# A change to a kernel

A Trainium2 kernel in raw Bass. Each change is traced through the code before it is run; then its result is given, and at the end why.

## The inputs

From the reference program:

~~~python
D_MODEL = 1024
BATCH = 1
SEQ = 256
DEPTH = 1
GRID_W = 64
CTX_LEN = 256
HEAD_DIM = 64
GLA_WIDTH = D_MODEL // 4
RWKV_WIDTH = D_MODEL // 4
SSD_WIDTH = D_MODEL - GLA_WIDTH - RWKV_WIDTH
GLA_HEADS = GLA_WIDTH // HEAD_DIM
GLA_DV = HEAD_DIM
GLA_DK = HEAD_DIM // 2
GLA_KEY_WIDTH = GLA_HEADS * GLA_DK
GLA_GATE_RANK = 16
GLA_GATE_TAU = 16.0
GLA_CHUNK = 16
RWKV_HEADS = RWKV_WIDTH // HEAD_DIM
RWKV_N = HEAD_DIM
RWKV_DECAY_RANK = 32
RWKV_A_RANK = 32
RWKV_GATE_RANK = 64
RWKV_DECAY_SCALE = 0.606531
RWKV_LN_EPS = 64e-5
SSD_HEADS = SSD_WIDTH // HEAD_DIM
SSD_P = HEAD_DIM
SSD_N = 128
SSD_GROUPS = 2
SSD_CONV = 4
SSD_CHUNK = 64
N_EXPERTS = 32
TOP_K = 4
D_FF = D_MODEL
SWIGLU_LIMIT = 7.0
SWIGLU_ALPHA = 1.702
NORM_EPS = 1e-6
GLA_COLS = 2 * GLA_KEY_WIDTH + 2 * GLA_WIDTH + 2 * GLA_GATE_RANK
RWKV_COLS = 3 * RWKV_WIDTH + 2 * RWKV_DECAY_RANK + RWKV_A_RANK + RWKV_GATE_RANK
SSD_XBC = SSD_WIDTH + 2 * SSD_GROUPS * SSD_N
IN_COLS = GLA_COLS + RWKV_COLS + SSD_COLS
~~~

The reference program's inputs, by name, type and shape:

~~~text
x: float32 [1, 256, 1024]
c: float32 [1, 1024]
ctx: float32 [1, 256, 1024]
c_ctx: float32 [1024]
w_ada: float32 [1, 1024, 6144]
b_ada: float32 [1, 6144]
norm1_g: float32 [1, 1024]
norm2_g: float32 [1, 1024]
w_in: float32 [1, 1024, 3280]
gla_gate_w: float32 [1, 2, 16, 128]
gla_gate_b: float32 [1, 2, 128]
gla_norm_g: float32 [1, 4, 64]
rw_mu: float32 [1, 2, 928]
rw_w0: float32 [1, 2, 256]
rw_w2: float32 [1, 2, 32, 256]
rw_a0: float32 [1, 256]
rw_a2: float32 [1, 32, 256]
rw_g2: float32 [1, 64, 256]
rw_kk: float32 [1, 256]
rw_ka: float32 [1, 256]
rw_rk: float32 [1, 4, 64]
rw_lnx_g: float32 [1, 4, 64]
rw_lnx_b: float32 [1, 4, 64]
ssd_conv_w: float32 [1, 4, 1024]
ssd_conv_b: float32 [1, 1024]
ssd_dt_bias: float32 [1, 2, 8]
ssd_a_log: float32 [1, 2, 8]
ssd_d: float32 [1, 8]
ssd_norm_g: float32 [1, 512]
w_out: float32 [1, 1024, 1024]
router_w: float32 [1, 1024, 32]
router_b: float32 [1, 32]
moe_w_gu: float32 [1, 32, 1024, 2048]
moe_b_gu: float32 [1, 32, 2048]
moe_w_down: float32 [1, 32, 1024, 1024]
moe_b_down: float32 [1, 32, 1024]
final_norm_g: float32 [1024]
~~~

## The kernel

This version passes the check below. Parts that the changes do not touch are left out, as marked.

~~~python
from contextlib import ExitStack
import concourse.bass as bass
import numpy as np
from concourse import mybir
from concourse.alu_op_type import AluOpType as ALU
F32 = mybir.dt.float32
I32 = mybir.dt.int32
ACT = mybir.ActivationFunctionType
P = 128
D, L, NT = 1024, 256, 512
KD = D // P
GRID_W = 64
DECAY = 0.606531
E, TOPK, FF, SLOTS = 32, 4, 1024, 64
LOWEST = -3.0e38
EXTRA = L * TOPK // SLOTS
WORDS = 53152
RING = 8
# ... lines 19 to 33 left out
def constants():
    u, t = np.arange(P)[:, None], np.arange(P)[None, :]
    same = u // 64 == t // 64
# ... lines 37 to 46 left out
    last[:, 65] = (np.arange(P) // E + 1) * SLOTS
# ... lines 48 to 58 left out
        self.full, self.free, self.at = full, free, {}
# ... lines 60 to 68 left out
        g, _, before, _ = self.at[name]
# ... lines 70 to 79 left out
        g, _, before, _ = self.at[name]
        eng.wait_ge(self.free[g], before + parts)
    def emptied(self, eng, name):
        g, _, _, after = self.at[name]
# ... lines 84 to 108 left out
    at = {}
# ... lines 110 to 121 left out
DOUBLINGS = 6
# ... lines 123 to 141 left out
def rwkv_round_table():
    t = []
    def both(name, bank, parts=1):
# ... lines 145 to 147 left out
    def prepare(s, part):
        if part == 0:
            both(f"cu{s}", upper)
        if part == 1:
            both(f"ab{s}", lower)
        if part == 2:
            both(f"ak{s}", lower)
        if part == 3:
            both(f"bk{s}", lower)
            both(f"at{s}", upper)
        if part == 4:
            both(f"bv{s}", lower)
    def conclude(s, part):
        if part == 0:
            both(f"qg{s}", lower)
        if part == 1:
            both(f"mt{s}", lower)
        if part == 2:
            both(f"nv{s}", lower)
        if part == 3 and s > 0:
            both(f"rs{2 * s}", lower)
        if part == 4 and s < 3:
            both(f"rs{2 * s + 1}", lower)
        if part == 5 and s >= 2:
            both(f"ol{s}", lower)
    for part in range(4):
        prepare(0, part)
    for s in range(4):
# ... lines 176 to 180 left out
        if s:
            for part in range(5):
                conclude(s - 1, part)
# ... lines 184 to 189 left out
    for part in (0, 1, 2, 3, 5):
        conclude(3, part)
    t.append(("ro", 0, 1))
    return t
def hybrid_block(nc, a):
    with ExitStack() as ctx:
        sem = lambda name: ctx.enter_context(nc.semaphore(name))
        arena = ctx.enter_context(nc.sbuf_tensor("arena", [P, WORDS], F32))
        ints = ctx.enter_context(nc.sbuf_tensor("ints", [P, 2 * EXTRA + 8], I32))
        PS = ctx.enter_context(nc.psum_tensor("PS", [P, 8, 512], F32))
# ... lines 200 to 291 left out
        PLAIN, TURNED, SERIES = 0, 1, 2
# ... lines 293 to 311 left out
        over = lambda first, n: Area(first.offset, first.offset + n)
# ... lines 313 to 328 left out
        hg = mb_.take(2, KD, 2 * SLOTS)
        h2k, bgrow = ma.take(2, D), ma.take(FF)
        bdn, m5r, fgr = bgrow, hg[:, 1].rearrange("p k t -> p (k t)"), held[1][:, 0:D]
        this_e = ma.take(SLOTS)
# ... lines 333 to 339 left out
        after = lambda first, n: Area(first.offset, first.offset + n)
        masks = Area(C_TXB * P, C_IOTA * P)
        m5h, glu, lin, sgm = (masks.take(512) for _ in range(4))
        biases = after(w0b, 768)
        act_, selw = biases.take(512), biases.take(2, 2, SLOTS)
        factors = after(W2A, 1024)
        ye, actT = factors.take(512), factors.take(4, 2, SLOTS)
        rows = after(csil, 768)
        SW, sel = rows.take(2, L), rows.take(2, 2 * SLOTS)
        gT = after(rtw, 256).take(L)
        small_masks = after(C[:, C_SMALL, :], 256)
        rt1, rt2 = small_masks.take(2, E), small_masks.take(2, E)
        left = small_masks.take(2, E + 4)
        BD = slice(64, 64 + E)
        rtwA = lin[:, 0:KD * E].rearrange("p (k e) -> p k e", k=KD)
        r2 = small[:, 46:48]
        partial = glu[:, 0:L]
        msk3 = act_[:, 0:192].rearrange("p (a b) -> p a b", a=2)
        by_half = small[:, 53:57]
        ring_start = first_blocks + [slots[0], slots[2], slots[4]] + [xT.rearrange("p k t -> p (k t)"), after_cat]
        ring = [arena[:, ap.offset:ap.offset + 4096] for ap in ring_start] + held
        result = ring[0][:, 0:2 * D].rearrange("p (a b) -> p a b", a=2)
        full = [sem(f"pair_full{g}") for g in range(5)]
        free = [sem(f"pair_free{g}") for g in range(5)]
        R = Rounds(round_table(), full, free)
        bank_full = [sem(f"bank_full{g}") for g in range(8)]
        bank_free = [sem(f"bank_free{g}") for g in range(8)]
        Q = Rounds(rwkv_round_table(), bank_full, bank_free)
        named = lambda names: [sem(n) for n in names.split()]
        ident_in = sem("ident_in")
        consts_in, params_in, x_in, mats_in, xT_in = named("consts_in params_in x_in mats_in xT_in")
        late_in, hg_part = sem("late_in"), sem("hg_part")
        zeroed = sem("zeroed")
        slot_full = {s: sem(f"slot_full{s}") for s in (0, 1, 2, 3, 4, 5, 12, 13)}
        ring_full = [sem(f"ring_full{r}") for r in range(RING + 2)]
        ring_free = [sem(f"ring_free{r}") for r in range(RING + 2)]
        slot_free = {s: sem(f"slot_free{s}") for s in (0, 1, 2, 3, 4, 5, 12, 13)}
        vec_step, act_step, moe_vec = named("vec_step act_step moe_vec")
        pool_step, kk_norm, shift_init = named("pool_step kk_norm shift_init")
        silu_c, squares1, var1, root_ready, diag_ready, mod_ready = named("silu_c squares1 var1 root_ready diag_ready mod_ready")
        conv_init, conv_silu = named("conv_init conv_silu")
        h_by_vec, h_by_act = named("h_by_vec h_by_act")
        dt_abs, dt_exp, dt_ready, ctx_w, xw_ready = named("dt_abs dt_exp dt_ready ctx_w xw_ready")
        E_ready, w_ready, ssq_ready, sn_std = named("E_ready w_ready ssq_ready sn_std")
        gz_abs, gz_exp, g_ready, gkw_ready, qi_exp, qi_ready = named("gz_abs gz_exp g_ready gkw_ready qi_exp qi_ready")
        lv_arg, lv_exp, lk_ready, level_half, gsq_ready, gn_std, gla_done = named("lv_arg lv_exp lk_ready level_half gsq_ready gn_std gla_done")
        rw_tanh, rz_sig, lw_ready, kk_sq, rw_pre, gate_sig = named(
            "rw_tanh rz_sig lw_ready kk_sq rw_pre gate_sig")
        rw_in, squares_ready, cat_ready, ssd_done = named("rw_in squares_ready cat_ready ssd_done")
        block_parts, out_parts = named("block_parts out_parts")
        first_out, half_by_token, sums_ready = named("first_out half_by_token sums_ready")
        hats_ready, diag_set, series_set = named("hats_ready diag_set series_set")
        rows_ready, = named("rows_ready")
        rt_max, rt_exp, mask_ready, gates_ready, onehot_ready = named("rt_max rt_exp mask_ready gates_ready onehot_ready")
        sel_ready, selw_ready, gathered, hg_ready, glu_ready, sig_ready, act_ready = named(
# ... lines 395 to 401 stand in the diff
                return PS[:, 7, 0:min(n, 512)]
            return PS[:, 2 * g:2 * g + 2, :].rearrange("p a b -> p (a b)")[:, 0:n]
        def bank_of(name):
            return PS[:, 2 * R.group(name) + 1, :]
        def o_of(h):
            return h % 2 * 2 + h // 2
        def bank(name, n=512):
            return PS[:, Q.group(name), 0:n]
        def kept(j):
            return slice(PLAIN, SERIES + 1) if j < DOUBLINGS - 2 else slice(PLAIN, SERIES + 1, 2) if j == DOUBLINGS - 2 else slice(SERIES, SERIES + 1)
        def doubled(name, u, j):
            return PS[:, Q.group(name) + u, 0:384].rearrange("p (m x t) -> p m x t", m=2, x=3)[:, :, kept(j), :]
        def banks(name, n):
            b = Q.group(name)
            return PS[:, b:b + 2, 0:n].rearrange("p b (c y) -> p b c y", c=2)
        def small_mask(i, *shape):
            m = C[:, C_SMALL:C_SMALL + 3, :].rearrange("p a b -> p (a b)")[:, 64 * i:64 * i + 64]
            for _ in shape:
                m = m.unsqueeze(1)
            return m.to_broadcast([P, *shape, 64])
        def tile_of(s, d):
            return TILE_ORDER[d][s]
        def tile_cols(s, d):
            return slice(tile_of(s, d) * P, tile_of(s, d) * P + P)
        def lat_cols(s, d):
            return slice((tile_of(s, d) - 2) * P, (tile_of(s, d) - 1) * P)
        def state(d, i):
            return Nv[d][:, d, :, :] if i == 1 else Sh[d][:, i - 2, :, :]
        def chunk_of(i, d):
            return i % 2 if d == 0 else 1 - i % 2
        def Cb(i, n=1):
            return C[:, i:i + n, :].rearrange("p a b -> p (a b)")
        loads = [(s, 2, "ada", 2 * m) for m, s in enumerate((0, 2, 4, 12))]
        def streamed(kind, n):
            return (2 * ((n + 1) % 2), 2, "in", n) if kind == "in" else (4 + n % 2, 1, "ada", n)
        used, n_ada = [], 8
        for g, names in enumerate(W_GROUPS):
            for name in names:
                for j in range(len(PROJ[name])):
                    if name == names[-1] and j == len(PROJ[name]) - 1:
                        used.append(("in", g))
                    for _ in range(ADA_LOAD_AFTER.get((name, j), 0)):
                        used.append(("ada", n_ada))
                        n_ada += 1
        loads += [streamed(kind, n) for kind, n in (("in", 0), ("ada", 8), ("in", 1), ("ada", 9))]
        loads += [streamed(kind, n + 2) for kind, n in used if n + 2 < (len(W_GROUPS) if kind == "in" else 24)]
        loads += [(2 + n, 1, "out", n) for n in range(4)]
        base = [0] * 14
        holder = [None] * 14
        place, before = {}, {}
        for s, width, kind, n in loads:
            before[kind, n] = sorted({h for h in holder[s:s + width] if h})
            base[s] += 1
# ... lines 455 to 467 left out
        def ring_at(m, i, s, past=False):
            q = PER * i + s
            r, used = q % RING, q // RING
            here = isinstance(m, int) and m == AHEAD
            if here and q in (4, 5):
                return RING + q - 4, 0
            if r in (4, 5) and (here or past):
                used -= 1
            return r, m * 3 + used
# ... lines 477 to 480 left out
        def _(sp):
# ... lines 482 to 484 left out
            def load_ada(n):
                s = place["ada", n][0]
                slot_wait("ada", n)
                if n < 8:
                    first = arena[:, slots[s].offset:slots[s].offset + 4096]
                    sp.dma_start(first, a["ada_first"][n // 2].rearrange("p k c -> p (k c)")).then_inc(slot_full[s], 16)
# ... lines 491 to 509 left out
            def load_slot(r, e, s):
                src = gu_k[bass.ds(e, 1), s, :, :] if s < 4 else dn_k[bass.ds(e, 1), s - 4, :, :]
                sp.dma_start(ring[r], src.rearrange("a p c -> p (a c)")).then_inc(ring_full[r], 16)
            def load_part(r, e, s, x):
                at = slice(512 * x, 512 * x + 512)
                src = gu_k[bass.ds(e, 1), s, :, :].rearrange("a p c -> p (a c)")[:, at]
                sp.dma_start(ring[r][:, at], src).then_inc(ring_full[r] if x == 7 else block_parts, 16)
# ... lines 517 to 544 left out
            for x in range(2):
                sp.dma_start(bgrow[32 * x:32 * x + E, :], a["moe_b_gu"][0, :, FF * x:FF * x + FF]).then_inc(late_in, 16)
# ... lines 547 to 555 left out
            for q in range(RING, PER * GROUP):
                r, used = q % RING, q // RING
                sp.wait_ge(ring_free[r], used)
                load_slot(r, q // PER, q % PER)
            def load_group(m, past=False):
                for i in range(GROUP):
                    for s in range(PER):
                        r, used = ring_at(m, i, s, past)
                        if r < RING:
                            sp.wait_ge(ring_free[r], used)
# ... lines 566 to 573 left out
            with sp.If(extra > 0):
                with sp.Fori(0, extra) as j:
                    e = sp.value_load(ints[0:1, bass.ds(j + 8, 1)], min_val=0, max_val=E - 1)
                    for s in range(PER):
                        r, used = extra_at(j, s)
                        sp.wait_ge(ring_free[r], used)
                        load_slot(r, e, s)
            for i in range(2):
                sp.wait_ge(out_ready, i + 1)
                sp.dma_start(a["out"][0, i * P:(i + 1) * P, :], result[:, i, :]).then_inc(out_done, 16)
            sp.wait_ge(out_done, 32)
# ... lines 585 to 644 left out
        def _(act):
# ... lines 646 to 873 left out
            for half in range(2):
                for t in range(2):
# ... lines 876 to 880 left out
                    act.activation(h2k[:, t, at], pair(f"xk{t}")[:, at], ACT.Square, scale=D ** -0.5,
                                   accum_out=by_half[:, 2 * half + t:2 * half + t + 1]).then_inc(sums_ready, 1)
# ... lines 883 to 899 left out
            def copy_gathered(half, count, buffer, bank):
                act.wait_ge(gathered, count)
                for j in range(4):
                    k = 4 * half + j
                    ins = act.activation(hg[:, buffer, k, :], PS[:, bank, P * j:P * j + P], ACT.Identity,
# ... lines 905 to 914 left out
            def copy_selT(n, buffer):
                act.wait_ge(selT_done, n + 1)
                act.copy(SW[:, buffer, :], PS[:, 3, 0:L]).then_inc(sw_ready, 1)
            def expert(m, i, gathers):
# ... lines 919 to 922 left out
                copy_actT(n, 0, PS[:, 3, 0:256])
                if gathers:
                    copy_gathered(i % 2, n + 3, (i // 2 + 1) % 2, 2)
                copy_actT(n, 1, PS[:, 0, 0:256])
            def extra_expert(j):
                n = j + E
                act.wait_ge(gathered, j + (E + 1))
                for k in range(KD):
                    ins = act.activation(hg[:, 1, k // 2, SLOTS * (k % 2):SLOTS * (k % 2) + SLOTS], PS[:, 2, SLOTS * k:SLOTS * k + SLOTS], ACT.Identity,
# ... lines 932 to 938 left out
                copy_actT(n, 0, PS[:, 3, 0:256])
                copy_actT(n, 1, PS[:, 0, 0:256])
# ... lines 941 to 956 left out
            for i in range(2):
                act.wait_ge(scattered, i + 1)
                act.activation(h2k[:, i, :], PS[:, 4 + 2 * i:6 + 2 * i, :].rearrange("p a b -> p (a b)"), ACT.Square, scale=D ** -0.5,
                               accum_out=small[:, 16 + i:17 + i]).then_inc(f_sq, 1)
                act.wait_ge(f_sq, i + 1)
# ... lines 962 to 978 left out
        def _(dve):
# ... lines 980 to 1342 left out
            def outputs_out(s):
                for d in range(2):
# ... lines 1345 to 1348 left out
                    y = PS[:, Q.group(name):Q.group(name) + 2, 0:256].rearrange("p b (x c t) -> p b x c t", x=2, c=2)
# ... lines 1350 to 1434 left out
            R.arrived(dve, "rt")
            R.drained("rt", dve.tensor_copy(partial, pair("rt", L)))
            dve.wait_ge(sums_ready, 4)
            dve.scalar_tensor_tensor(out=r2, in0=by_half[:, 0:2], scalar=EPS, in1=by_half[:, 2:4], op0=ALU.add, op1=ALU.add).then_inc(sums_ready, 1)
            dve.wait_ge(root_ready, 3)
            run(dve.reciprocal(r2, r2))
            R.arrived(dve, "rs")
            for t in range(2):
                ins = dve.scalar_tensor_tensor(out=lgt[:, t, :], in0=pair("rs")[:, E * t:E * t + E], scalar=r2[:, t:t + 1], in1=router_row,
                                               op0=ALU.mult, op1=ALU.add)
                if t == 0:
                    step(ins)
            R.drained("rs", ins)
            R.emptied(dve, "rs")
            for i in range(2):
                step(dve.max(top8[:, i, :], lgt[:, i, :]))
            settle()
            step(dve.memset(top8[:, :, TOPK:8], LOWEST))
            bce = lambda c: c.to_broadcast([P, 2, E])
            dve.tensor_tensor(rt1, lgt, bce(top8[:, :, 0:1]), ALU.subtract).then_inc(rt_max, 1)
            settle()
            for i in range(2):
                step(dve.match_replace(out=left[:, i, :], in_to_replace=top8[:, i, :], in_values=wide[:, i, :], imm_value=-LOWEST))
            settle()
            dve.tensor_tensor(rt2, left[:, :, 0:E], lgt, ALU.not_equal).then_inc(mask_ready, 1)
            dve.wait_ge(mask_ready, 1)
            dve.tensor_copy(msk3.rearrange("p a (r e) -> p a r e", r=3), rt2.unsqueeze(2).to_broadcast([P, 2, 3, E])).then_inc(mask_ready, 1)
            dve.wait_ge(rt_exp, 1)
            run(dve.tensor_tensor(gates, rt1, rt2, ALU.mult))
            run(dve.tensor_reduce(small[:, 34:36], gates, mybir.AxisListType.X, ALU.add))
            run(dve.reciprocal(small[:, 34:36], small[:, 34:36]))
            dve.tensor_tensor(gates, gates, bce(small[:, 34:36].unsqueeze(2)), ALU.mult).then_inc(gates_ready, 1)
            R.arrived(dve, "pos")
            R.drained("pos", dve.scalar_tensor_tensor(out=spos, in0=pair("pos", 64).rearrange("p (a b) -> p a b", a=2), scalar=1.0, in1=rt2, op0=ALU.add, op1=ALU.mult))
            R.emptied(dve, "pos")
            run(dve.tensor_scalar(spos, spos, -1.0, None, ALU.add))
            slot_ids = C[:, C_IOTA, :][:, 0:SLOTS]
            def select_pair(first):
                for i in range(2):
                    for b in range(2):
                        ins = dve.tensor_scalar(sel[:, i, SLOTS * b:SLOTS * b + SLOTS], slot_ids, spos[:, i, bass.ds(first + b, 1)], r2[:, i:i + 1], ALU.is_equal, ALU.mult)
                        ins.then_inc(sel_ready, 1)
            select_pair(0)
            cd = cand[0:96, :]
            lastc = C[:, C_IOTA, :]
            R.arrived(dve, "gt")
            step(dve.tensor_scalar(cd[:, 0:1], bank_of("gt")[0:96, 256:257], lastc[0:96, 66:67], None, ALU.is_gt))
            R.drained("gt", dve.tensor_copy(gT[BD, :], bank_of("gt")[BD, 0:L]))
            def weigh_tokens(e, pos):
                for i in range(2):
                    ins = dve.tensor_scalar(selw[:, i, :, :], slot_ids.unsqueeze(1).to_broadcast([P, 2, SLOTS]), pos(i), gates[:, i, bass.ds(e, 1)],
                                            ALU.is_equal, ALU.mult)
                    ins.then_inc(selw_ready, 1)
# ... lines 1488 to 1500 stand in the diff
                    dve.wait_ge(moe_vec, at + 1)
                    dve.scalar_tensor_tensor(out=lin[:, cols], in0=lin[:, cols], scalar=1.0, in1=glu[:, cols], op0=ALU.add, op1=ALU.mult).then_inc(moe_vec, 1)
                    dve.wait_ge(moe_vec, at + 2)
                    dve.wait_ge(sig_ready, n * 2 + (half + 1))
                    dve.tensor_tensor(act_[:, cols], lin[:, cols], sgm[:, cols], ALU.mult).then_inc(act_ready, 1)
            def expert(m, i, weighs, selects, closing=None, past=False):
                n = m * GROUP + i
# ... lines 1508 to 1514 stand in the diff
                if selects:
                    dve.wait_ge(gathered, n + 3)
                    select_pair(n + 3)
                if closing:
                    closing()
                r, used = ring_at(m, i, 5, past)
                dve.wait_ge(ring_free[r], used + 1)
                dve.tensor_tensor(ye, PS[:, 3, :], m5h, ALU.mult).then_inc(ye_ready, 1)
            def extra_expert(j, e):
                dve.wait_ge(selT_done, j + E)
                for i in range(2):
                    dve.tensor_scalar(xpos[:, i:i + 1], spos[:, i, bass.ds(e, 1)], ibase[:, bass.ds(j + E, 1)], None, ALU.subtract).then_inc(extra_pos, 1)
                dve.wait_ge(extra_pos, j * 2 + 2)
                for i in range(2):
                    dve.tensor_scalar(sel[:, i, 0:SLOTS], slot_ids, xpos[:, i:i + 1], r2[:, i:i + 1], ALU.is_equal, ALU.mult).then_inc(sel_ready, 1)
                weigh_tokens(e, lambda i: xpos[:, i:i + 1])
                def up_done():
                    r, used = extra_at(j, 3)
                    dve.wait_ge(ring_free[r], used + 1)
                activate(j + E, up_done)
                r, used = extra_at(j, 5)
                dve.wait_ge(ring_free[r], used + 1)
                dve.tensor_tensor(ye, PS[:, 3, :], m5h, ALU.mult).then_inc(ye_ready, 1)
            weigh_tokens(0, pos_of(0))
            dve.wait_ge(late_in, 48)
            R.emptied(dve, "m5")
            dve.tensor_tensor(bdn[BD, :], bdn[BD, :], m5r[BD, :], ALU.mult).then_inc(bias_gated, 1)
            dve.wait_ge(gathered, 2)
            select_pair(2)
            def overflow_places():
                R.arrived(dve, "idx")
                R.drained("idx", dve.tensor_copy(cd[:, 1:2], bank_of("idx")[0:96, 0:1]))
                R.emptied(dve, "idx")
                dve.tensor_scalar(onehot[0:96, :], lastc[0:96, 0:EXTRA], cd[:, 1:2], cd[:, 0:1], ALU.is_equal, ALU.mult).then_inc(onehot_ready, 1)
            def overflow_list():
                R.arrived(dve, "lst")
                step(dve.tensor_copy(ints[:, 0:1], bank_of("lst")[:, 0:1]))
                step(dve.tensor_copy(ints[:, 8:8 + EXTRA], bank_of("lst")[:, 16:16 + EXTRA]))
                dve.wait_ge(zeroed, 2)
                R.drained("lst", dve.tensor_copy(ibase[:, E:E + EXTRA], bank_of("lst")[:, 32:32 + EXTRA]))
            def gains(half):
                R.arrived(dve, f"fg{half}")
                R.drained(f"fg{half}", dve.tensor_copy(fgr[:, 512 * half:512 * half + 512], bank_of(f"fg{half}")))
            LAST = E // GROUP - 1
            with dve.Fori(0, AHEAD) as m:
                for i in range(GROUP):
                    expert(m, i, True, i % 2 == 1)
            for i in range(GROUP):
                expert(AHEAD, i, True, i % 2 == 1, (overflow_places, lambda: gains(0), overflow_list, lambda: gains(1))[i])
            with dve.Fori(AHEAD + 1, LAST) as m:
                for i in range(GROUP):
                    expert(m, i, True, i % 2 == 1, None, True)
            for i in range(GROUP):
# ... lines 1568 to 1576 left out
            for i in range(2):
                y = PS[:, 4 + 2 * i:6 + 2 * i, :].rearrange("p a b -> p (a b)")
                dve.wait_ge(root_ready, 4 + i)
                run(dve.reciprocal(small[:, 42 + i:43 + i], small[:, 18 + i:19 + i]))
                dve.scalar_tensor_tensor(out=result[:, i, :], in0=y, scalar=small[:, 42 + i:43 + i], in1=fgr, op0=ALU.mult, op1=ALU.mult).then_inc(out_ready, 1)
        @block.tensor
        def _(pe):
            owed = []
            def mm(out, lhsT, rhs, start=True, stop=True, skip=False):
                ins = pe.matmul(out, lhsT, rhs, start=start, stop=stop, skip_group_check=skip)
                return ins
# ... lines 1588 to 1597 left out
            def modulation(n):
# ... lines 1599 to 1602 left out
                for j in range(4):
                    at = slots[s].offset + 512 * j + 2048 * (n % 2)
                    ins = mm(pair("ada0")[32 * j:32 * j + 32, 0:512], csil[:, n, :], arena[:, at:at + 512], start=n == 0, stop=n == 7, skip=True)
# ... lines 1606 to 1620 left out
            def modulation_sums(i, part):
                if part == 0:
# ... lines 1623 to 1625 left out
                for m in range(4 * part, 4 * part + 4):
                    ins = mm(pair(f"mt{i}")[:, m:m + 1], mod_products[:, m, :], Cb(C_ONE)[:, 0:1])
                if part == 3:
# ... lines 1629 to 1650 left out
            def time_steps():
                R.claim(pe, "dtp")
                pe.wait_ge(mats_in, 16)
                for k in range(KD):
                    j = k % 4
                    w = dtw_and_next[:, 16 * k:16 * k + 32]
                    ins = mm(pair("dtp")[32 * j:32 * j + 32, 0:512], w, hT[:, k, :], start=k < 4, stop=k >= 4, skip=True)
# ... lines 1658 to 1689 left out
            def level(i, part):
                name = f"l{i}"
                if part == 0:
# ... lines 1693 to 1698 left out
                for s in range(2):
                    t = 1 - s if i == 1 else s
                    for hh in range(2):
                        rows = slice(32 * (2 * part + hh), 32 * (2 * part + hh) + 32)
                        at = 512 * hh + 256 * part + s * P
                        ins = mm(pair(name)[:, at:at + P], src[rows, 0, s * P:s * P + P], src[rows, 1, t * P:t * P + P])
                if part == 0:
# ... lines 1706 to 1791 left out
            def head_pair(q):
# ... lines 1793 to 1801 left out
                for i, ((lo, hi), of) in enumerate(terms):
                    for hh in range(2):
                        h = 2 * q + hh
                        ins = mm(pair(f"yp{q}")[64 * hh:64 * hh + 64, lo:hi], *of(h, slice(64 * h, 64 * h + 64)),
                                 start=i == 0, stop=i == len(terms) - 1, skip=True)
# ... lines 1807 to 1821 left out
            def head_sums(part):
                if part == 0:
# ... lines 1824 to 1828 left out
                for t, cols, terms in sums[2 * part:2 * part + 2]:
                    for i, (m, u) in enumerate(terms):
                        ins = mm(pair("cc")[:, 16 * t + cols.start:16 * t + cols.stop], Cb(m), adt[:, u, cols], start=i == 0, stop=i == len(terms) - 1)
                if part == 3:
# ... lines 1833 to 1840 left out
            def gla_out():
# ... lines 1842 to 1845 left out
                for q in range(2):
                    for p in range(2):
                        h = 2 * q + p
                        for t in range(2):
                            mm(pair("go")[64 * p:64 * p + 64, 256 * q:256 * q + 256], gvk[:, 2 + t, 64 * h:64 * h + 64], att[:, h, t, :],
                               start=t == 0, stop=False, skip=True)
                    for d in range(2):
                        ins = mm(pair("go")[:, 256 * q:256 * q + 256], gSt[:, d, P * q:P * q + P], qI[:, d, :], start=False, stop=d == 1, skip=True)
# ... lines 1854 to 1903 left out
            for part in range(4):
                project_in("rk", 1, range(2 * part, 2 * part + 2))
                modulation_sums(2, part)
# ... lines 1907 to 1946 left out
            for x, rows in enumerate((A2, mod[:, 24:32, 0])):
                for i in range(2):
                    for half in range(2):
                        ins = mm(pair("cr")[64 * half:64 * half + 64, 64 + 8 * x + i:72 + 8 * x + i:2],
                                 Cb(C_ID).rearrange("p (q i) -> p i q", i=2)[:, i, :], rows[:, half:8:2], skip=True)
# ... lines 1952 to 1966 left out
            def mix_matrices(s):
                for d in range(2):
# ... lines 1969 to 1972 left out
                    out = PS[:, Q.group(name):Q.group(name) + 2, :]
# ... lines 1974 to 1982 left out
            def key_matrices(s):
                for d in range(2):
                    name, lat = f"ak{s}{d}", s >= 2
                    Q.claim(pe, name)
                    out = PS[:, Q.group(name):Q.group(name) + 2, :]
# ... lines 1988 to 2019 left out
            def double(s, j, d):
# ... lines 2021 to 2028 left out
                def out(r, u):
                    return PS[halves(u), Q.group(name) + r, 0:384].rearrange("p (m x t) -> p m x t", m=2, x=3)
                for r, u in tiles:
                    mm(out(r, u)[:, :, SERIES, :], ident[halves(r), halves(r)], XT[d][halves(r), s % 2, u, :, SERIES, :], stop=False, skip=True)
                for m in range(2):
                    if j < DOUBLINGS - 1:
                        for r, u in tiles:
                            x = XT[d][halves(r), s % 2, u, m]
                            mm(out(r, u)[:, m, PLAIN, :], x[:, TURNED, :], x[:, PLAIN, :], start=False, stop=False, skip=True)
                    first = TURNED if j < DOUBLINGS - 2 else SERIES
                    for r, u in tiles:
                        x = XT[d][halves(r), s % 2, u, m]
                        ins = mm(out(r, u)[:, m, first:SERIES + 1, :], x[:, PLAIN, :], x[:, first:SERIES + 1, :], start=False, stop=m == 1, skip=True)
# ... lines 2042 to 2055 left out
            def transitions(s, upper):
                for d in range(2):
# ... lines 2058 to 2062 left out
                    out = PS[:, Q.group(name):Q.group(name) + 2, :]
# ... lines 2064 to 2068 left out
            def updates(s):
                for d in range(2):
                    name, tt = f"nv{s}{d}", tile_of(s, d)
                    Q.claim(pe, name)
                    out = PS[:, Q.group(name):Q.group(name) + 2, :]
                    for c in range(2):
                        for x in range(2):
                            for p in range(2):
                                for q in range(2):
                                    h = 2 * c + p
                                    mv = QG[d][halves(q), o_of(h), 0, :] if x else Vt[halves(q), tt, 64 * h:64 * h + 64]
                                    ins = mm(out[halves(p), q, 64 * c:64 * c + 64], bt_of(s, d, 1 - x, q, h), mv, start=x == 0, stop=x == 1, skip=True)
# ... lines 2081 to 2091 left out
            def outputs(s):
                for d in range(2):
                    name, tt = f"ol{s}{d}", tile_of(s, d)
                    Q.claim(pe, name)
                    out = PS[:, Q.group(name):Q.group(name) + 2, :]
                    for c in range(2):
# ... lines 2098 to 2101 left out
                        for x in range(2):
                            for p in range(2):
                                for q in range(2):
                                    h = 2 * c + p
                                    st = QG[d][halves(q), o_of(h), 0, :] if x else Vt[halves(q), tt, 64 * h:64 * h + 64]
                                    ins = mm(out[halves(p), q, P + 64 * c:P + 64 * c + 64], st, (mb if x else mk)[d][halves(q), s - 2, o_of(h), :],
                                             start=x == 0, stop=x == 1, skip=True)
# ... lines 2109 to 2164 left out
            for tt in (2, 3):
                for q in range(2):
                    for c in range(2):
                        at = L * c + P * (tt - 2) + 64 * q
                        for d in range(2):
                            s = TILE_ORDER[d].index(tt)
                            i = 2 * s + (q if d == 0 else 1 - q)
                            for p in range(2):
                                ins = mm(bank("ro")[halves(p), at:at + 64], state(d, i)[halves(p), c, :], rhop[d][halves(p), s - 2, q, c, :],
                                         start=d == 0, stop=d == 1, skip=True)
            Q.filled("ro", ins)
            def project(i, tiles_k):
                for k in tiles_k:
# ... lines 2178 to 2183 left out
                    for j in range(4):
                        m = 4 * i + j
                        ins = mm(pair(f"w{i}")[:, L * j:L * j + L], w[:, m * P:m * P + P], cat[:, k, :],
                                 start=k == 4 and j % 2 == 0, stop=k == 3, skip=True)
# ... lines 2188 to 2204 left out
            for j in (4, 6):
                for k in (2, 3):
                    w = slots[place["out", 1][0]].rearrange("p (k c) -> p k c", k=2)[:, k % 2, :]
                    for m in (j, j + 1):
                        ins = mm(pair("w1")[:, L * (m - 4):L * (m - 4) + L], w[:, m * P:m * P + P], cat[:, k, :], start=False, stop=k == 3, skip=True)
# ... lines 2210 to 2219 left out
            def router_by_block(i):
                if i == 0:
                    R.claim(pe, "rt")
                for k in range(4 * i, 4 * i + 4):
                    j = k % 4
                    ins = mm(pair("rt")[32 * j:32 * j + 32, 0:L], rtwA[:, k, :], xT[:, k, :], start=k < 4, stop=k >= 4, skip=True)
                if i == 1:
                    R.filled("rt", ins)
            def residual(t, i):
                if i == 0:
                    R.claim(pe, f"xk{t}")
                for k in range(4 * i, 4 * i + 4):
                    ins = mm(pair(f"xk{t}")[:, k * P:k * P + P], xT[:, k, t * P:t * P + P], ident, start=k % 4 == 0, stop=False, skip=True)
# ... lines 2233 to 2244 left out
            router_by_block(1)
            R.claim(pe, "rs")
            R.emptied(pe, "rt")
            for t in range(2):
                ins = mm(pair("rs")[:, E * t:E * t + E], partial[:, t * P:t * P + P], C[:, C_IOTA, 96:128])
            R.filled("rs", ins)
            R.claim(pe, "m5")
            R.filled("m5", spread_columns(pair("m5"), lambda k: mod[:, 40 + k, 0:1]))
            R.claim(pe, "pos")
            pe.wait_ge(mask_ready, 1)
            mm(pair("pos")[:, 0:E], Cb(C_TX), rt2[:, 0, :])
            mm(pair("pos")[:, E:2 * E], Cb(C_ONE), rt2[:, 0, :], stop=False)
            R.filled("pos", mm(pair("pos")[:, E:2 * E], Cb(C_TX), rt2[:, 1, :], start=False))
            for name in ("xk0", "xk1"):
                R.emptied(pe, name)
            def scatter(buffer, ts, last=False):
                for t in ts:
                    for half in range(2):
                        rows = slice(64 * half, 64 * half + 64)
                        ins = mm(PS[:, 4 + 2 * t + half, :], SW[rows, buffer, t * P:t * P + P], ye[rows, :], start=False, stop=last, skip=True)
                return ins
            def weighted_bias(t):
                pe.wait_ge(bias_gated, 1)
                for half in range(2):
                    mm(PS[:, 4 + 2 * t + half, :], gT[BD, t * P:t * P + P], bdn[BD, 512 * half:512 * half + 512], start=False, stop=False, skip=True)
            def keep_warm(n, bank=2):
                for _ in range(n):
                    mm(PS[:, bank, 0:P], ident, ident)
            def gather(half, bank):
                for k in range(4):
                    for t in range(2):
                        ins = mm(PS[:, bank, P * k:P * k + P], h2k[:, t, (4 * half + k) * P:(4 * half + k) * P + P], sel[:, t, :], start=t == 0, stop=t == 1)
                ins.then_inc(gathered, 1)
            def up(n, at, hidden, between, by_halves=False):
                for k in range(KD):
                    r, used = at(k // 2)
                    if k % 2 == 0:
                        pe.wait_ge(ring_full[r], used * 16 + 16)
                    if by_halves and k == 4:
                        pe.wait_ge(hg_ready, n + 2)
                        between()
                    w = ring[r][:, 2048 * (k % 2):2048 * (k % 2) + 2048]
                    for x in range(2):
                        for half in range(2):
                            ins = mm(PS[64 * half:64 * half + 64, x, :], hidden(k),
                                     w[:, 1024 * x + 512 * half:1024 * x + 512 * half + 512], start=k == 0, stop=k == 7, skip=True)
                    if k % 2 == 1:
                        ins.then_inc(ring_free[r], 1)
                    if k == 0 and not by_halves:
                        between()
                    if k == 3:
                        pe.wait_ge(te_ready, n + 1)
                        for x in range(2):
# ... lines 2298 to 2303 stand in the diff
                    ins = pe.transpose(PS[:, 3, t * P:t * P + P], selw[:, t, :, :].rearrange("p a b -> p (a b)"), ident)
                ins.then_inc(selT_done, 1)
            def turn(n, half, dst):
                pe.wait_ge(act_ready, n * 2 + (half + 1))
                if half == 0:
                    pe.wait_ge(sw_ready, n + 2)
# ... lines 2310 to 2321 stand in the diff
                            ins = mm(PS[64 * half:64 * half + 64, 3, :], actT[:, k, h, :], w[:, k, 512 * half:512 * half + 512],
                                     start=h == 0 and k == 0, stop=h == 1 and k == 3, skip=True)
                    ins.then_inc(ring_free[r], 1)
            def expert(m, i, gathers, opening=None, aside=None, past=False):
                n = m * GROUP + i
                at = lambda s: ring_at(m, i, s, past)
                first = isinstance(m, int) and n == 0
                def scatter_before():
                    if not first:
                        pe.wait_ge(ye_ready, n + 1)
                        pe.wait_ge(sw_ready, n + 1)
                        scatter((i + 1) % 2, (0,))
# ... lines 2334 to 2340 stand in the diff
                    scatter((i + 1) % 2, (1,))
                turn(n, 0, PS[:, 3, 0:256])
                if gathers:
                    if i % 2 == 0:
                        pe.wait_ge(sel_ready, n * 2 + 8)
                    pe.wait_ge(hg_ready, n + 2)
                    gather(i % 2, 2)
                turn(n, 1, PS[:, 0, 0:256])
                if aside:
                    aside()
                down(n, at)
            def final_gains(half):
                name = f"fg{half}"
                R.claim(pe, name)
                for k in range(4):
                    ins = mm(bank_of(name)[:, k * P:k * P + P], pc[:, 80 + 4 * half + k:81 + 4 * half + k].to_broadcast([P, P]), ident)
                R.filled(name, ins)
            def extra_expert(j):
                n = j + E
                at = lambda s: extra_at(j, s)
                pe.wait_ge(ye_ready, n + 1)
                pe.wait_ge(sw_ready, n + 1)
                scatter(1, (0, 1))
                select_back(n)
                pe.wait_ge(sel_ready, j * 2 + (2 * E + 2))
                for k in range(KD):
                    for t in range(2):
                        ins = mm(PS[:, 2, SLOTS * k:SLOTS * k + SLOTS], h2k[:, t, k * P:k * P + P], sel[:, t, 0:SLOTS], start=t == 0, stop=t == 1)
                ins.then_inc(gathered, 1)
                pe.wait_ge(hg_ready, j + (E + 1))
                packed = hg[:, 1, 0:4, :].rearrange("p k t -> p (k t)")
                up(n, at, lambda k: packed[:, SLOTS * k:SLOTS * k + SLOTS], lambda: None)
                turn(n, 0, PS[:, 3, 0:256])
                turn(n, 1, PS[:, 0, 0:256])
                down(n, at)
            def gates_by_expert():
                R.claim(pe, "gt")
                pe.wait_ge(mask_ready, 2)
                for t in range(2):
                    mm(bank_of("gt")[0:96, 256:257], msk3[:, t, :], C[:, C_ONE, 0:1], start=t == 0, stop=t == 1)
                pe.wait_ge(late_in, 48)
                pe.wait_ge(gates_ready, 1)
                for t in range(2):
                    ins = mm(bank_of("gt")[BD, t * P:t * P + P], gates[:, t, :], ident, skip=True)
                R.filled("gt", ins)
            def overflow_places():
                R.claim(pe, "idx")
                R.filled("idx", mm(bank_of("idx")[0:96, 0:1], C[0:96, C_TX, 0:96], cand[0:96, 0:1]))
            def overflow_list():
                R.claim(pe, "lst")
                pe.wait_ge(onehot_ready, 1)
                mm(bank_of("lst")[:, 0:1], C[0:96, C_ONE, :], cand[0:96, 0:1])
                mm(bank_of("lst")[:, 16:32], C[0:96, C_IOTA, 64:65].to_broadcast([96, P]), onehot[0:96, :])
# ... lines 2394 to 2426 left out
            for t in range(2):
                scatter(1, (t,), last=True).then_inc(scattered, 1)
_KEPT = ["moe_w_gu", "moe_b_gu", "moe_w_down", "moe_b_down"]
def lay_out(inputs):
    one = {name: np.asarray(value)[0] for name, value in inputs.items() if name not in ("c", "c_ctx", "final_norm_g")}
# ... lines 2432 to 2436 left out
    columns = [rows(one["b_ada"]), rows(inputs["c"]), rows(inputs["c_ctx"]), rows(one["norm1_g"]), rows(one["norm2_g"]),
               rows(inputs["final_norm_g"])]
# ... lines 2439 to 2479 left out
~~~

## The check

Each version is built for the chip and then run in the instruction-level simulator with its race detector on. The run must end, and the outputs must be finite and agree with the reference within bounds. A version can fail by a data race, a semaphore race, a deadlock, NaN or inf, wrong values, a read of memory that it has not written, or a refusal by the build. The simulator fills memory that was never written with NaN and refuses most reads of bytes that still belong to an earlier tile. The race detector takes semaphore waits and drains, with what follows from them, as order. Queue order serves between TensorE's matmuls and transposes, except in the row-tile case below; on another engine it does not order a compute instruction's write after an earlier compute instruction's read, whatever the distance. It also counts as data races, when nothing orders them, two engines on one PSUM bank and 32-partition quadrant, reads included; two matmuls from different row tiles of one tiling mode into one bank and quadrant; and two Pool instructions in which different Q7 cores both read or both write the same 16 partitions, the cores being counted from each operand's start partition. A wait on an engine's compute instruction covers its earlier compute instructions. Most reads of SBUF or PSUM bytes last written under another tensor's name are refused, padding included.

## Change 1, to the kernel above

~~~diff
--- before.py
+++ after.py
@@ -395,7 +395,7 @@
             "sel_ready selw_ready gathered hg_ready glu_ready sig_ready act_ready")
         ye_ready, selT_done, sw_ready, scattered, bias_gated = named("ye_ready selT_done sw_ready scattered bias_gated")
         actT_done, actT_ready, te_ready, extra_pos = named("actT_done actT_ready te_ready extra_pos")
-        f_sq, out_ready, out_done = named("f_sq out_ready out_done")
+        f_sq, out_ready, out_done, half_up, bias_up = named("f_sq out_ready out_done half_up bias_up")
         def pair(name, n=1024):
             g = R.group(name)
             if g == 4:
@@ -1488,13 +1488,20 @@
                 dve.tensor_copy(this_e[0:2 * E, :], lastc[0:2 * E, bass.ds(e + 96, 1)].to_broadcast([2 * E, SLOTS])).then_inc(te_ready, 1)
             def pos_of(e):
                 return lambda i: spos[:, i, bass.ds(e, 1)]
-            def activate(n, up_done):
-                up_done()
+            def activate(n, up_done, by_halves=False):
+                if not by_halves:
+                    up_done()
                 for half in range(2):
                     cols = slice(256 * half, 256 * half + 256)
                     at = n * 4 + 2 * half
                     by_rest = lambda ap: ap[:, cols].rearrange("p (k q) -> p q k", k=2)
                     of_half = lambda x: PS[:, x, :].rearrange("p (q k) -> p q k", k=4)[:, :, 2 * half:2 * half + 2]
+                    if by_halves:
+                        of_half = lambda x: PS[:, half, 256 * x:256 * x + 256].rearrange("p (q k) -> p q k", k=2)
+                        if half == 0:
+                            dve.wait_ge(half_up, 1)
+                        else:
+                            up_done()
                     dve.tensor_scalar(by_rest(glu), of_half(0), LIMIT, None, ALU.min).then_inc(glu_ready, 1)
                     dve.tensor_scalar(by_rest(lin), of_half(1), LIMIT, -LIMIT, ALU.min, ALU.max).then_inc(moe_vec, 1)
                     dve.wait_ge(glu_ready, n * 2 + (half + 1))
@@ -1508,7 +1515,7 @@
                 def up_done():
                     r, used = ring_at(m, i, 3, past)
                     dve.wait_ge(ring_free[r], used + 1)
-                activate(n, up_done)
+                activate(n, up_done, isinstance(m, int) and n == E - 1)
                 if weighs:
                     dve.wait_ge(selT_done, n + 1)
                     weigh_tokens(n + 1, pos_of(n + 1))
@@ -2298,6 +2305,37 @@
                             for half in range(2):
                                 mm(PS[64 * half:64 * half + 64, x, :], this_e[32 * x:32 * x + E, :],
                                    bgrow[32 * x:32 * x + E, 512 * half:512 * half + 512], start=False, stop=False, skip=True)
+            def up_by_halves(n, at, hidden, between):
+                by_half = lambda ap, hf: ap.rearrange("p (q k) -> p q k", k=4)[:, :, 2 * hf:2 * hf + 2]
+                def part(k, hf):
+                    w = ring[at(k // 2)[0]][:, 2048 * (k % 2):2048 * (k % 2) + 2048]
+                    for x in range(2):
+                        for half in range(2):
+                            ins = mm(PS[64 * half:64 * half + 64, hf, 256 * x:256 * x + 256].rearrange("p (q k) -> p q k", k=2), hidden(k),
+                                     by_half(w[:, 1024 * x + 512 * half:1024 * x + 512 * half + 512], hf),
+                                     start=k == 0 and x == 0, stop=k == 7, skip=True)
+                    return ins
+                for j in range(4):
+                    r, used = at(j)
+                    pe.wait_ge(ring_full[r], used * 16 + 16)
+                    for k, hf in ((2 * j, 0), (2 * j + 1, 0), (2 * j, 1), (2 * j + 1, 1)) if j == 3 else ((2 * j, 0), (2 * j, 1), (2 * j + 1, 0), (2 * j + 1, 1)):
+                        ins = part(k, hf)
+                        if (k, hf) == (7, 0):
+                            ins.then_inc(half_up, 1)
+                    ins.then_inc(ring_free[r], 1)
+                    if j == 0:
+                        between()
+                    if 1 <= j < 3:
+                        x = j - 1
+                        pe.wait_ge(te_ready, n + 1)
+                        if x:
+                            pe.wait_ge(bias_up, 1)
+                        for hf in range(2):
+                            for half in range(2):
+                                ins = mm(PS[64 * half:64 * half + 64, hf, 256 * x:256 * x + 256].rearrange("p (q k) -> p q k", k=2), this_e[32 * x:32 * x + E, :],
+                                   by_half(bgrow[32 * x:32 * x + E, 512 * half:512 * half + 512], hf), start=False, stop=False, skip=True)
+                        if x == 0:
+                            ins.then_inc(bias_up, 1)
             def select_back(n):
                 pe.wait_ge(selw_ready, n * 2 + 2)
                 for t in range(2):
@@ -2310,12 +2348,14 @@
                 for c in range(2):
                     ins = pe.transpose(dst[:, c * P:c * P + P], act_[:, (2 * half + c) * P:(2 * half + c + 1) * P], ident)
                 ins.then_inc(actT_done, 1)
-            def down(n, at):
+            def down(n, at, second_turn=None):
                 for h in range(2):
                     r, used = at(4 + h)
                     pe.wait_ge(ring_full[r], used * 16 + 16)
                     w = ring[r].rearrange("p (k c) -> p k c", k=4)
                     for k in range(4):
+                        if h == 0 and k == 2 and second_turn:
+                            second_turn()
                         if h == 0 and k % 2 == 0:
                             pe.wait_ge(actT_ready, n * 2 + (k // 2 + 1))
                         for half in range(2):
@@ -2334,7 +2374,14 @@
                     select_back(n)
                 if i % 2 == 0:
                     pe.wait_ge(hg_ready, n + (1 if first else 2))
-                up(n, at, lambda k: hg[:, i // 2, k, SLOTS * (i % 2):SLOTS * (i % 2) + SLOTS], scatter_before, first)
+                tokens_of = lambda k: hg[:, i // 2, k, SLOTS * (i % 2):SLOTS * (i % 2) + SLOTS]
+                if isinstance(m, int) and n == E - 1:
+                    up_by_halves(n, at, tokens_of, scatter_before)
+                    scatter((i + 1) % 2, (1,))
+                    turn(n, 0, PS[:, 3, 0:256])
+                    down(n, at, lambda: turn(n, 1, PS[:, 0, 0:256]))
+                    return
+                up(n, at, tokens_of, scatter_before, first)
                 if opening:
                     opening()
                 if not first:
~~~

### Trace

1. The diff, hunk by hunk.
- Hunk 1 adds semaphores `half_up` and `bias_up`.
- Hunk 2: VectorE `activate` gains `by_halves`. It reads `PS[:, half, 256*x:256*x+256]` as (q, k=2), after `half_up >= 1` for half 0 and `up_done()` for half 1.
- Hunk 3 turns `by_halves` on for a Python-int `m` with `n == E - 1`, that is n = 31.
- Hunk 4: new TensorE `up_by_halves`. It writes PSUM banks 0 and 1 (index `hf`), reads `ring`, `hg`, `this_e`, `bgrow`, waits on `ring_full`, `te_ready`, `bias_up`, and increments `half_up`, `bias_up`, `ring_free`.
- Hunk 5: `down` calls `second_turn()` at h = 0, k = 2.
- Hunk 6: expert 31 runs `up_by_halves`, `scatter`, `turn(n, 0, bank 3)`, then `down` with `turn(n, 1, PS[:, 0, 0:256])` inside, and returns.

2. Layout. Old: bank x holds gate (x = 0) or linear (x = 1), column c = 4q + k, and half `hf` takes k in {2hf, 2hf+1}. New: `by_half` picks the same k from the weights, shape [128, 128, 2]. The output lands in bank hf at columns 256x + 2q + k', also 256 elements. VectorE's new `of_half(x)` reads bank `half` at those columns as (q, 2), the shape `by_rest` already has. Partitions `64*half` still select the 512-column half of FF. The values map correctly.

3. Accumulation flags. `start=k == 0 and x == 0`. The Trainium skill, page "PSUM — Partial Sum Buffer", states that a first matmul clears the written-bits over the whole bank on the quadrants it writes, and later matmuls overwrite where the bit is clear. In `part(0, 0)`, x = 0 with half 0 clears bank 0 quadrants 0-1, and half 1 clears quadrants 2-3. Then x = 1 writes columns 256:512 with clear bits and overwrites. `part(0, 1)` does this for bank 1. For k = 1..7 and the biases everything adds. No later start falls on banks 0 or 1 before they are read.

4. Row tiles of the bias matmuls. `this_e[32*x:32*x+E]` puts x = 0 on rows 0-31 and x = 1 on rows 32-63. These are two row tiles of one mode, and both now write banks 0 and 1 on all quadrants. Is there an order? At j = 1 the last of the four x = 0 matmuls increments `bias_up` to 1. At j = 2, `pe.wait_ge(bias_up, 1)` stands before the x = 1 matmuls and covers the earlier ones. The full-height matmuls between them belong to another tiling mode, so queue order serves. Expert 31 runs once, outside any `Fori`, so the count 1 is met by one increment only.

5. Ring counts. Each j waits `ring_full[r] >= used*16+16` as `up` did at even k, and increments `ring_free[r]` once, on the last matmul of the slot. Four increments, as before. At j = 3 the order is (6,0), (7,0), (6,1), (7,1): `half_up` goes on (7,0), `ring_free` on (7,1), so no instruction carries two increments. At j = 1 `ring_free` is attached before `ins` is rebound to the bias matmul.

6. VectorE against TensorE on banks 0 and 1. After `half_up >= 1`, every bank 0 write is done: k = 0..7 with hf = 0, and both biases (j = 1, 2). VectorE reads bank 0 while (6,1), (7,1) write bank 1, a different bank. Bank 1 is read after `up_done()`, which waits `ring_free` of slot 3, incremented by (7,1). The next writer of bank 0 is `turn(31, 1)`, behind `act_ready >= 64`, the last instruction of half 1, which covers VectorE's earlier bank 0 reads.

7. Early writes of `glu`, `lin`, `sgm`, `act_` half 0. Expert 30's readers of `act_` are its transposes, earlier on TensorE than (7,0), so `half_up` covers them. ScalarE's reads of `glu` for expert 30 precede the `sig_ready` waits VectorE already passed. VectorE's own reads of `glu` and `lin` in expert 30 are covered by `act_ready >= 62`, which TensorE waited on before (7,0).

8. First writes to banks 0 and 1 for expert 31. ScalarE's `copy_actT(30, 1, PS[:, 0, 0:256])` is awaited by `actT_ready >= 62` in `down(30)`. VectorE's reads for expert 30 are covered by `act_ready`. Both waits precede `part(0, 0)` on TensorE.

9. `between()` now follows four parts instead of k = 0. `scatter_before` waits `ye_ready >= 32` and `sw_ready >= 32`, then `scatter`s into banks 4, 5 and `select_back(31)` transposes into bank 3. The counts are unchanged and none depends on expert 31's up matmuls, so no cycle arises. `turn(31, 0)` still waits `sw_ready >= 33`, the ScalarE copy out of bank 3, before overwriting it.

10. The moved `turn(n, 1)`. TensorE order becomes: `turn(31, 0)` into bank 3 (`actT_done` +1); down h = 0 waits `actT_ready >= 63`; k = 0, 1 write bank 3; then `turn(31, 1)` waits `act_ready >= 64` and writes bank 0; then `actT_ready >= 64`; k = 2, 3. Does the down start overwrite bank 3 under ScalarE's read? The wait `actT_ready >= 63` is ScalarE's `copy_actT(n, 0, PS[:, 3, 0:256])`, so the read is finished. Does the transpose disturb the open group in bank 3? It clears bits of bank 0 only. ScalarE then reads bank 0 while TensorE stands at `actT_ready >= 64`. The body of `copy_actT` is left out; its order 0 then 1 is printed and matches TensorE's `actT_done` order. VectorE reaches `act_ready` 64 without anything from `down`, so no deadlock.

11. Dropped by the early `return`: `opening`, `gather`, `aside`. The call for expert 31 is in lines left out, so its arguments cannot be confirmed. On VectorE the side jobs are passed to group `AHEAD`, and `select_pair(n + 3)` has no pair beyond expert 31 to select. The `turn` and `down` increments are all kept.

12. Legality. The moving operand is fp32 with steps (4, 1), 256 columns. The output is 256 contiguous fp32 within one bank, starting at partition 0 or 64. `skip=True` is set on every new matmul. VectorE takes one PSUM input. Two more semaphores join roughly 150 named ones; the total cannot be formed from the printed lines, against the 256 on the core, of which some are reserved. No SBUF or PSUM space is added.

13. Weighing. No printed line shows a fault. The riskiest new accesses are the bias matmuls from two row tiles into one bank, closed by `pe.wait_ge(bias_up, 1)`, and VectorE's early read of bank 0, closed by `dve.wait_ge(half_up, 1)` with bank 1 kept separate. What remains open is the unseen call for expert 31 and the semaphore total. The version is expected to pass.

Verdict before the run: it passes the check (chance of passing: 82 in 100).

### Result

The version passed the check. It also gave the right result on a Trainium2 chip.

## Why change 1 passed

A near version failed with a data race:

~~~text
PsumBankConflict: PSUM bank conflict (core 0): PE WRITE(PS) and the earlier PE WRITE(PS) both use PSUM bank 0, partitions 0-31, and nothing orders them: the earlier instruction is PE instruction #4587 and engine PE is only synchronized with PE instructions through #4550. PSUM collision: two Tensor Engine matmuls from different row tiles (stationary operands at SBUF partitions 0 and 32, tiling mode 32x64) write the same PSUM bank quadrant (partitions 0-63 and 0-63) without ordering. The PE array runs different row tiles of one tiling mode concurrently; on trn2 this is NRT error 1004 (PSUM_COLLISION) at 4 or more fp32 columns per matmul and silently wrong sums at 1-2 columns.
[cut]
~~~

From that version to this one:

~~~diff
--- before.py
+++ after.py
@@ -396,5 +396,5 @@
         ye_ready, selT_done, sw_ready, scattered, bias_gated = named("ye_ready selT_done sw_ready scattered bias_gated")
         actT_done, actT_ready, te_ready, extra_pos = named("actT_done actT_ready te_ready extra_pos")
-        f_sq, out_ready, out_done, half_up = named("f_sq out_ready out_done half_up")
+        f_sq, out_ready, out_done, half_up, bias_up = named("f_sq out_ready out_done half_up bias_up")
         def pair(name, n=1024):
             g = R.group(name)
@@ -2329,8 +2329,12 @@
                         x = j - 1
                         pe.wait_ge(te_ready, n + 1)
+                        if x:
+                            pe.wait_ge(bias_up, 1)
                         for hf in range(2):
                             for half in range(2):
-                                mm(PS[64 * half:64 * half + 64, hf, 256 * x:256 * x + 256].rearrange("p (q k) -> p q k", k=2), this_e[32 * x:32 * x + E, :],
+                                ins = mm(PS[64 * half:64 * half + 64, hf, 256 * x:256 * x + 256].rearrange("p (q k) -> p q k", k=2), this_e[32 * x:32 * x + E, :],
                                    by_half(bgrow[32 * x:32 * x + E, 512 * half:512 * half + 512], hf), start=False, stop=False, skip=True)
+                        if x == 0:
+                            ins.then_inc(bias_up, 1)
             def select_back(n):
                 pe.wait_ge(selw_ready, n * 2 + 2)
~~~

The change folds gate and linear into one bank per `hf`: `PS[64 * half:64 * half + 64, hf, 256 * x:256 * x + 256]`. The bias matmuls take `this_e[32 * x:32 * x + E, :]` as stationary operand, so x = 0 starts at SBUF partition 0 and x = 1 at partition 32, each 32 rows by 64 columns. In `up` the same matmuls write bank x, so each row tile has its own bank and needs no wait. In `up_by_halves` both row tiles write banks 0 and 1.

The deciding rule is stated by the check, by the message and by the Trainium skill, page "PSUM — Partial Sum Buffer", which agree: different row tiles of one tiling mode must not write one bank and quadrant without synchronisation; on trn2 that raises error 1004 at 4 or more fp32 columns, and these write 256.

The near version lacked the order. Its message names stationary operands at partitions 0 and 32, mode 32x64, bank 0, output partitions 0-63, which fits the `hf` = 0, `half` = 0 bias matmuls of j = 1 and j = 2. The sixteen full-height matmuls of slot 2 between them (four `part` calls of four matmuls each) did not count as order. Here `ins.then_inc(bias_up, 1)` on the last x = 0 matmul and `pe.wait_ge(bias_up, 1)` before x = 1 supply it.

The trace in hindsight. Step 4 decided the case: it named the two row tiles now sharing banks 0 and 1 and closed them with `pe.wait_ge(bias_up, 1)`, the pair the near version's message reports. Step 6 closed the early read of bank 0 with `half_up`. Steps 7 and 10 rested on left-out ScalarE lines (the `sig_ready` producer, the body of `copy_actT`), steps 4 and 11 on the left-out call for expert 31, and step 12's "roughly 150" semaphores fits the 152 that the printed lines declare before the change, though left-out lines could add more. The pass settles the doubts left open: the build accepted the two added semaphores, and the early `return` dropped nothing that the test needed.

To carry over. When a change to a PSUM layout makes matmuls of one tiling mode whose stationary operands start at different 32-partition offsets write the same bank and quadrant, check for a TensorE wait before the later tile that covers the earlier tile's last matmul, or an explicit drain between them. Queue order and full-height matmuls in between did not satisfy the check.
